# A change to a kernel

A Trainium2 kernel in Tile. Each change is traced through the code before it is run; then its result is given, and at the end why.

## The inputs

From the reference program:

~~~python
D_MODEL = 1024
BATCH = 1
SEQ = 1024
DEPTH = 1
DEC_BATCH = 1
DEC_SEQ = 64
PAST_LEN = 1024
CHUNK = 64
N_HEADS = 16
HEAD_DIM = 64
D_ATT = N_HEADS * HEAD_DIM
D_CONV = D_MODEL
CONV_W = 31
N_PAST_CHUNKS = 8
ATT_PAST = N_PAST_CHUNKS * CHUNK
REL_CLIP = 128
D_FF = 2816
FFN_W = 3
PLE_DIM = 256
N_IN = 2 * D_CONV + 3 * D_ATT + 2 * D_MODEL
SPLITS = [D_CONV, 2 * D_CONV, 2 * D_CONV + D_ATT, 2 * D_CONV + 2 * D_ATT, 2 * D_CONV + 3 * D_ATT]
EPS = 1e-6
NEG_INF = -1e30
kernel_name = "streaming_conformer_hybrid_step"
_first_inputs = setup_inputs
_narrow_inputs = setup_inputs
~~~

The reference program's inputs, by name, type and shape:

~~~text
x_prompt: float32 [1, 1024, 1024]
x_sample: float32 [1, 64, 1024]
p_prompt: float32 [1, 1, 1024, 256]
p_sample: float32 [1, 1, 64, 256]
cache_att_k: float32 [1, 1, 512, 16, 64]
cache_att_v: float32 [1, 1, 512, 16, 64]
state_conv: float32 [1, 1, 30, 1024]
state_ffn_conv: float32 [1, 1, 2, 2816]
norm_mix: float32 [1, 1024]
w_in: float32 [1, 1024, 7168]
conv_dw: float32 [1, 31, 1024]
conv_dw_b: float32 [1, 1024]
conv_ln_g: float32 [1, 1024]
conv_ln_b: float32 [1, 1024]
w_conv_out: float32 [1, 1024, 1024]
rel_table: float32 [1, 16, 257]
w_att_out: float32 [1, 1024, 1024]
b_gate: float32 [1, 2048]
w_out: float32 [1, 1024, 1024]
norm_ffn: float32 [1, 1024]
w_ffn_up: float32 [1, 1024, 5632]
ffn_dw: float32 [1, 3, 2816]
ffn_dw_b: float32 [1, 2816]
w_ffn_down: float32 [1, 2816, 1024]
norm_ple: float32 [1, 1024]
w_ple_gate: float32 [1, 1024, 1024]
w_ple_proj: float32 [1, 256, 1024]
norm_final: float32 [1024]
~~~

## The kernel

This version passes the check below. Parts that the changes do not touch are left out, as marked.

~~~python
from contextlib import ExitStack
import numpy as np
import concourse.bass as bass
import concourse.tile as tile
from concourse import mybir
from concourse._compat import with_exitstack
F32 = mybir.dt.float32
F32R = mybir.dt.float32r
AF = mybir.ActivationFunctionType
ALU = mybir.AluOpType
PSUM = bass.MemoryType.PSUM
DRAM = bass.MemoryType.DRAM
P = 128
D = 1024
KT = 8
SEQ = 1024
SMP = 64
T = SEQ + SMP
DFF = 2816
NF = DFF // P
NH = 16
PAST = 512
CW = 31
EPS = 1e-6
BIG = 1e30
GR = [(0, 384), (384, 384), (768, 320)]
CW_S = 2 * (CW - 1) + SEQ
UW = 1152
CCOL = SEQ + (CW - 1) + SMP
CGR = [(0, 384), (384, 384), (768, CCOL - 768)]
UPW = 2 + SEQ + 2 + SMP
PAIR = 2184
KW = SEQ + PAST + SMP
RATIO = 0.48
PCOLS = {}
_o = 0
for _n, _c in (("norm_mix", 8), ("conv_dw", 8 * CW), ("conv_dw_b", 8), ("conv_ln_g", 8), ("conv_ln_b", 8),
               ("b_gate", 16), ("norm_ffn", 8), ("ffn_dw", NF * 3), ("ffn_dw_b", NF), ("norm_ple", 8),
               ("norm_final", 8), ("state_conv", 8 * (CW - 1)), ("state_ffn", NF * 2)):
    PCOLS[_n] = _o
    _o += _c
NPAR = _o
@with_exitstack
def encoder_step(ctx: ExitStack, tc: tile.TileContext, I, O):
# ... lines 45 to 48 left out
    const = ctx.enter_context(tc.tile_pool(name="const", bufs=1))
    dram = ctx.enter_context(tc.tile_pool(name="dram", bufs=1, space=DRAM))
    wp = ctx.enter_context(tc.tile_pool(name="wp", bufs=2))
    xc = ctx.enter_context(tc.tile_pool(name="xc", bufs=8))
    ap_ = ctx.enter_context(tc.tile_pool(name="pa", bufs=8))
    ident = const.tile([P, P], F32, name="ident")
    cc = const.tile([P, NPAR + 4 * NF + 10], F32, name="cc")
# ... lines 56 to 59 left out
    e_d = dram.tile([NH, 767], F32, name="e_d")
    f_d = [dram.tile([P, 767], F32, name="f_d") for _ in range(NH)]
    a_d = dram.tile([KT, P, 2, T], F32, name="a_d")
    s_d = dram.tile([16, P, T], F32, name="s_d")
    def pc(name, i):
        o = PCOLS[name] + i
        return par[:, o:o + 1]
    units = []
    w_in, w_up, w_down = I["w_in"], I["w_ffn_up"], I["w_ffn_down"]
    ws = {"loaded": 0, "split": 0, "used": 0}
    raws, hls = {}, {}
    bp_ = [None]
    def w_load():
        i = ws["loaded"]
        if i >= len(units):
            return
        src, k, _ = units[i]
        t = wp.tile([P, KT, P], F32, tag="raw", name="raw", bufs=2)
        dma_in(out=t[:, 0:k, :], in_=src)
        raws[i] = t
        ws["loaded"] += 1
    def w_split():
        i = ws["split"]
        if i >= len(units):
            return
        while ws["loaded"] <= i:
            w_load()
        _, k, big = units[i]
        raw = raws.pop(i)
        if big:
            pool, tag = (ap_, "pair") if big == "a" else (bp_[0], "pb")
            hl = pool.tile([P, 2, KT, P], F32R, tag=tag, name="wbig")
        else:
            hl = wp.tile([P, 2, KT, P], F32R, tag="whl", name="whl", bufs=2)
        nc.scalar.activation(out=hl[:, 0, 0:k, :], in_=raw[:, 0:k, :], func=AF.Copy)
        nc.vector.tensor_tensor(out=hl[:, 1, 0:k, :], in0=raw[:, 0:k, :], in1=hl[:, 0, 0:k, :].bitcast(F32),
                                op=ALU.subtract)
        hls[i] = hl
        ws["split"] += 1
    def w_use():
        i = ws["used"]
        while ws["split"] <= i:
            w_split()
        ws["used"] += 1
        return hls.pop(i)
    def w_ahead(n=1):
        while ws["split"] < min(ws["used"] + n, len(units)):
            w_split()
        while ws["loaded"] < min(ws["split"] + 2, len(units)):
            w_load()
    def mm3(ps, hl, rhs, c0, n, K=KT, hook=None, wsel=None):
        wsel = wsel or (lambda hl, s, k: hl[:, s, k, :])
        for k in range(K):
            r = rhs[k]
            nc.tensor.matmul(ps, lhsT=wsel(hl, 0, k), rhs=r[:, 0, c0:c0 + n], start=(k == 0), stop=False)
            nc.tensor.matmul(ps, lhsT=wsel(hl, 0, k), rhs=r[:, 1, c0:c0 + n], start=False, stop=False)
            nc.tensor.matmul(ps, lhsT=wsel(hl, 1, k), rhs=r[:, 0, c0:c0 + n], start=False, stop=(k == K - 1))
            if type(hook) is dict:
                if k in hook:
                    hook[k]()
            elif hook is not None and k == K // 2 - 1:
                hook()
    def split_into(dst, c0, n, src, scale=1.0):
        nc.scalar.activation(out=dst[:, 0, c0:c0 + n], in_=src, func=AF.Copy, scale=scale)
        nc.vector.scalar_tensor_tensor(out=dst[:, 1, c0:c0 + n], in0=src, scalar=scale,
                                       in1=dst[:, 0, c0:c0 + n].bitcast(F32), op0=ALU.mult, op1=ALU.subtract)
    misc = [None]
    def norm_parts(srcs, gain, R, n, dst, c0, tmp, on_dve=(), between=None):
        hn = {}
        for f in range(KT + 1):
            if f < KT:
                if between is not None:
                    between(f)
                hn[f] = tmp()
                nc.vector.scalar_tensor_tensor(out=hn[f][:, 0:n], in0=srcs[f], scalar=pc(gain, f), in1=R[:, 0:n],
                                               op0=ALU.mult, op1=ALU.mult)
                nc.scalar.activation(out=dst[f][:, 0, c0:c0 + n], in_=hn[f][:, 0:n], func=AF.Copy)
            if f >= 1:
                eng = nc.vector if f - 1 in on_dve else nc.gpsimd
                eng.tensor_tensor(out=dst[f - 1][:, 1, c0:c0 + n], in0=hn[f - 1][:, 0:n],
                                  in1=dst[f - 1][:, 0, c0:c0 + n].bitcast(F32), op=ALU.subtract)
    def col_mean(acc_ap, n, name, add_eps, power):
        nt = (n + P - 1) // P
        ps = misc[0].tile([P, 512], F32, tag="m", name="st_ps")
        for t in range(nt):
            nc.tensor.matmul(ps[:, t:t + 1], lhsT=acc_ap[:, t * P:(t + 1) * P], rhs=ones, start=True, stop=True)
        nc.vector.tensor_scalar(out=sv[:, 0:nt], in0=ps[:, 0:nt], scalar1=EPS if add_eps else 0.0, scalar2=None,
                                op0=ALU.add)
        if power:
            nc.gpsimd.tensor_tensor(out=rv[:, 0:nt], in0=sv[:, 0:nt], in1=mhalf[:, 0:nt], op=ALU.pow)
            return rv
        return sv
    def spread(col, n, ps=None):
        nt = (n + P - 1) // P
        if ps is None:
            ps = misc[0].tile([P, 512], F32, tag="m", name="sp_ps")
        for t in range(nt):
            nc.tensor.matmul(ps[:, t * P:(t + 1) * P], lhsT=col[:, t:t + 1].to_broadcast([P, P]), rhs=ident,
                             start=True, stop=True)
        return ps
    with tc.manual_schedule():
# ... lines 161 to 176 left out
        base = {"ga": 0, "gb": 8, "q": 16, "k": 24, "v": 32, "s": 40}
        for kind, i in order_1a:
            units.append((w_in[base[kind] + i], KT, False))
        for f in range(8):
            units.append((I["w_conv_out"][f], KT, False))
        for f in range(8):
            units.append((I["w_att_out"][f], KT, False))
        for f in range(8):
            units.append((I["w_out"][f], KT, "a" if f >= 2 else False))
        chunks = [[0, 1, 2, 3, 4], [5, 6, 7, 8, 9], [10, 11, 12, 13, 14], [15, 16, 17, 18, 19], [20, 21]]
        for ci, ch in enumerate(chunks):
            for i in ch:
                units.append((w_up[i], KT, False))
                units.append((w_up[NF + i], KT, False))
                if ci > 0 and i == (ch[-1] if ci == len(chunks) - 1 else ch[0]):
                    pch = chunks[ci - 1]
                    for f in range(8):
                        units.append((w_down[f][:, pch[0]:pch[-1] + 1, :], len(pch), False))
        for i in chunks[-1]:
            units.append((w_down[:, :, i, :].rearrange("f p c -> p f c"), KT, "b"))
        for f in range(8):
            units.append((I["w_ple_gate"][f], KT, {2: "a", 3: "a", 4: "b", 5: "b"}.get(f, False)))
        hT = [ap_.tile([P, 2, T], F32R, tag="pair", name="hT") for _ in range(KT)]
        xt = [xc.tile([P, CCOL], F32, tag="xc", name="xt") for _ in range(KT)]
        for g, (c0, n) in enumerate(GR):
            for f in range(KT):
                dma_in(out=xt[f][:, c0:c0 + n], in_=I["x"][:, f, c0:c0 + n])
            if g == 0:
                w_load()
                dma_act(out=ident, in_=I["ident"])
                dma_act(out=par, in_=I["par"])
# ... lines 208 to 212 left out
        at = att.enter_context(tc.tile_pool(name="att", bufs=1))
        pjp = att.enter_context(tc.tile_pool(name="pj", bufs=2, space=PSUM))
        ps_s = att.enter_context(tc.tile_pool(name="ps_s", bufs=1, space=PSUM))
        ps_t = att.enter_context(tc.tile_pool(name="ps_t", bufs=1, space=PSUM))
        ps_o = att.enter_context(tc.tile_pool(name="ps_o", bufs=1, space=PSUM))
        ps_m = att.enter_context(tc.tile_pool(name="ps_m", bufs=1, space=PSUM))
        misc[0] = ps_m
        hacc = at.tile([P, UW], F32, tag="lnb", name="hacc")
        hsq = [at.tile([P, KW], F32, tag=f"K{h}", name="hsq") for h in range(2)]
        hd = {}
        def sq_of(g, f):
            n = GR[g][1]
            return hsq[f % 2][:, f // 2 * 384:f // 2 * 384 + n]
        def head_sq(g, f):
            c0, n = GR[g]
            out = hacc[:, c0:c0 + n] if f == 0 else sq_of(g, f)
            nc.scalar.activation(out=out, in_=xt[f][:, c0:c0 + n], func=AF.Square)
        def head_add(g, f, eng):
            c0, n = GR[g]
            eng.tensor_tensor(out=hacc[:, c0:c0 + n], in0=hacc[:, c0:c0 + n],
                              in1=sq_of(g, f), op=ALU.add)
        def head_mean(g):
            hd[g] = col_mean(hacc[:, 384 * g:384 * g + 384], GR[g][1], "mix", True, True)
        def head_spread(g):
            hd[g] = spread(hd[g], GR[g][1], ps_o.tile([P, 512], F32, tag="o", name="hr_ps"))
        def head_parts(g, on_dve, between=None):
            c0, n = GR[g]
            norm_parts([xt[f][:, c0:c0 + n] for f in range(KT)], "norm_mix", hd[g], n, hT, c0,
                       lambda: at.tile([P, 640], F32, tag="s", name="hn", bufs=3), on_dve=on_dve, between=between)
        def head_small():
            rr = at.tile([NH, 257], F32, tag="kst", name="rr")
            dma_in(out=rr, in_=I["rel_rev"])
            et = at.tile([NH, 767], F32, tag="vst", name="et")
            nc.vector.tensor_scalar(out=et[:, 511:767], in0=rr[:, 0:256], scalar1=-1.0, scalar2=None, op0=ALU.mult)
            nc.vector.tensor_scalar(out=et[:, 0:511], in0=rr[:, 0:1].to_broadcast([NH, 511]), scalar1=-1.0,
                                    scalar2=None, op0=ALU.mult)
            dma_st(out=e_d, in_=et)
            bias_rows(0)
        def bias_rows(i):
            for hh in range(2 * i, 2 * i + 2):
                dma_st(out=f_d[hh], in_=e_d[hh:hh + 1, :].to_broadcast([P, 767]))
        bg = []
        debt = [0.0]
        def bg_tick(budget, most):
            debt[0] = min(debt[0] + budget, 2.5)
            while bg and debt[0] > 0 and most > 0:
                cost, fn = bg.pop(0)
                fn()
                debt[0] -= cost
                most -= 1
        c_t = {}
        u_t = {}
        def conv_jobs(f):
            st = {}
            def tap0():
                c_t[f] = xc.tile([P, CCOL], F32, tag="xc", name="c")
                u = u_t[f]
                nc.vector.tensor_scalar(out=c_t[f], in0=u[:, 0:CCOL], scalar1=pc("conv_dw", f * CW),
                                        scalar2=pc("conv_dw_b", f), op0=ALU.mult, op1=ALU.add)
            def tap(j):
                def go():
                    nc.vector.scalar_tensor_tensor(out=c_t[f], in0=u_t[f][:, j:j + CCOL],
                                                   scalar=pc("conv_dw", f * CW + j), in1=c_t[f],
                                                   op0=ALU.mult, op1=ALU.add)
                    if j == CW - 1:
                        u_t.pop(f)
                return go
            bg.append((0.7, tap0))
# ... lines 281 to 284 left out
        def ln_jobs():
            st = {}
            NT = (CCOL + P - 1) // P
            def add(f):
                def go():
                    if f == 1:
                        st["acc"] = xc.tile([P, UW], F32, tag="u", name="lacc", bufs=2)
                        nc.vector.memset(st["acc"][:, CCOL:UW], 0.0)
                    a = c_t[0] if f == 1 else st["acc"][:, 0:CCOL]
                    nc.vector.tensor_tensor(out=st["acc"][:, 0:CCOL], in0=a, in1=c_t[f], op=ALU.add)
                return go
            def mean(power):
                def go():
                    ps = misc[0].tile([P, 512], F32, tag="m", name="st_ps")
# ... lines 299 to 301 left out
                    st["v"] = at.tile([P, 12], F32, tag="lv", name="lv", bufs=3)
                    nc.vector.tensor_scalar(out=st["v"][:, 0:NT], in0=ps[:, 0:NT], scalar1=EPS if power else 0.0,
                                            scalar2=None, op0=ALU.add)
                    if power:
                        r = at.tile([P, 12], F32, tag="lv", name="lr", bufs=3)
                        h = at.tile([P, 12], F32, tag="lv", name="lh", bufs=3)
# ... lines 308 to 311 left out
            def spr(g):
                def go():
                    if g == 0:
                        st["B"] = at.tile([P, UW], F32, tag="lnb", name="lnb")
                    ps = misc[0].tile([P, 512], F32, tag="m", name="sp_ps")
                    for t in range(3):
                        nc.tensor.matmul(ps[:, t * P:(t + 1) * P],
                                         lhsT=st["v"][:, 3 * g + t:3 * g + t + 1].to_broadcast([P, P]), rhs=ident,
                                         start=True, stop=True)
                    nc.scalar.activation(out=st["B"][:, 384 * g:384 * g + 384], in_=ps[:, 0:384], func=AF.Copy)
                return go
            def center(f):
                return lambda: nc.vector.tensor_tensor(out=c_t[f], in0=c_t[f], in1=st["B"][:, 0:CCOL],
                                                       op=ALU.subtract)
            def square(f):
                def go():
                    if f == 0:
                        st["sq"] = xc.tile([P, UW], F32, tag="u", name="lsq", bufs=2)
                    out = st["acc"] if f == 0 else st["sq"]
                    nc.scalar.activation(out=out[:, 0:CCOL], in_=c_t[f], func=AF.Square)
                return go
            def add2(f):
                return lambda: nc.vector.tensor_tensor(out=st["acc"][:, 0:CCOL], in0=st["acc"][:, 0:CCOL],
                                                       in1=st["sq"][:, 0:CCOL], op=ALU.add)
            def scale(f):
                return lambda: nc.vector.tensor_tensor(out=c_t[f], in0=c_t[f], in1=st["B"][:, 0:CCOL], op=ALU.mult)
            def affine(f):
                return lambda: nc.scalar.activation(out=c_t[f], in_=c_t[f], func=AF.Identity,
                                                    scale=pc("conv_ln_g", f), bias=pc("conv_ln_b", f))
            def tanh(f):
                def go():
                    th = st["sq"] if f % 2 else st["acc"]
                    nc.scalar.activation(out=th[:, 0:CCOL], in_=c_t[f], func=AF.Tanh)
                return go
            def silu(f):
                def go():
                    th = st["sq"] if f % 2 else st["acc"]
                    nc.vector.scalar_tensor_tensor(out=c_t[f], in0=th[:, 0:CCOL], scalar=1.0, in1=c_t[f],
                                                   op0=ALU.add, op1=ALU.mult)
                return go
            def wait(t):
                bg.append((t, lambda: None))
            for f in range(1, KT):
                bg.append((1.24, add(f)))
            wait(2.5)
            bg.append((2.0, mean(False)))
            wait(1.0)
            for g in range(3):
# ... lines 360 to 384 left out
        pipe = []
        stages = {"s": [], "t": [], "pv": [], "at": []}
        def head_tiles(i):
            return cur[i]
        def step_S(st):
            i, p, h = st["i"], st["p"], st["h"]
            c = cur[i]
            smp = p == 8
            m = SMP if smp else P
            q0 = P * p
            if smp:
                n, k0, b0 = PAST + SMP, SEQ, 0
            else:
                k0 = max(0, P * p - PAST)
                n = P * p + P - k0
                b0 = 640 - n
            st.update(m=m, n=n, vb=(8 if smp else k0 // P), q0=q0)
            nh, w = (2, n // 2) if n > 512 else (1, n)
            ps = ps_s.tile([P, 2, 512], F32, tag="s", name="s_ps")
            hb = 64 * h
            for x in range(nh):
                a = k0 + x * w
                nc.tensor.matmul(ps[0:m, x, 0:w], lhsT=c["Q"][h][:, q0:q0 + m], rhs=c["K"][h][:, a:a + w],
                                 start=True, stop=False)
                nc.tensor.matmul(ps[0:m, x, 0:w], lhsT=c["QL"][hb:hb + 64, q0:q0 + m],
                                 rhs=c["K"][h][hb:hb + 64, a:a + w], start=False, stop=True)
            s = at.tile([P, 640], F32, tag="s", name="s", bufs=3)
            sm = at.tile([P, 3], F32, tag="sm", name="sm", bufs=6)
# ... lines 413 to 419 left out
        def step_T(st):
            m, n, s = st["m"], st["n"], st["s"]
            nb = (n + P - 1) // P
            ps = ps_t.tile([P, 1024], F32, tag="t", name="t_ps")
# ... lines 424 to 426 left out
            pt = at.tile([P, 640], F32, tag="pt", name="pt", bufs=2)
# ... lines 428 to 434 left out
        def step_PV(st):
            m, n, pt, h = st["m"], st["n"], st["pt"], st["h"]
            c = cur[st["i"]]
            o_ps = ps_o.tile([P, 512], F32, tag="o", name="o_ps")
# ... lines 439 to 445 left out
            if h == 0:
                c["o"] = at.tile([P, P], F32, tag="o", name="o", bufs=2)
# ... lines 448 to 450 left out
        def step_AT(st):
            m = st["m"]
            ps = ps_m.tile([P, 512], F32, tag="m", name="at_ps")
            nc.tensor.transpose(ps[:, 0:m], st["o"][0:m, :], ident[0:m, 0:m])
            aT = at.tile([P, 2, P], F32R, tag="aT", name="aT", bufs=2)
            split_into(aT, 0, m, ps[:, 0:m])
            dma_st(out=a_d[st["i"]][:, :, st["q0"]:st["q0"] + m], in_=aT[:, :, 0:m].bitcast(F32))
# ... lines 458 to 489 left out
        def load_head(i):
            c = cur[i]
            c["bias"] = []
            for h in range(2):
                b = at.tile([P, 640], F32, tag=f"bias{h}", name="bias")
                f0 = f_d[2 * i + h][0, 0:1]
                dma_in(out=b, in_=bass.AP(tensor=f0.tensor, offset=f0.offset + 127, ap=[[766, P], [1, 640]]))
                nc.gpsimd.memset(b[0:64, 576:640], BIG)
                nc.gpsimd.memset(b[64:128, 0:64], BIG)
                c["bias"].append(b)
        def kc_load(i):
            kc_t[i] = at.tile([P, 576], F32, tag="kst", name="kc")
            dma_in(out=kc_t[i][:, 0:PAST], in_=I["k_cache"][i])
        def kv_cache(i):
            c = cur[i]
            kc = kc_t.pop(i)
            for h in range(2):
                a = 64 * h
                nc.scalar.activation(out=c["K"][h][a:a + 64, SEQ:SEQ + PAST], in_=kc[a:a + 64, 0:PAST], func=AF.Copy)
            for h in range(2):
                a, b = (0, 64) if h == 0 else (64, 0)
                kt = c["K"][h]
                nc.vector.tensor_tensor(out=kt[b:b + 64, SEQ:SEQ + PAST], in0=kc[a:a + 64, 0:PAST],
                                        in1=kt[a:a + 64, SEQ:SEQ + PAST].bitcast(F32), op=ALU.subtract)
        kc_t = {}
        def segs(c0, n, base, sbase):
            out = []
            if c0 < SEQ:
                w = min(n, SEQ - c0)
                out.append((0, w, base + c0))
            if c0 + n > SEQ:
                w = c0 + n - SEQ
                out.append((n - w, w, sbase))
            return out
        def job_begin(kind, i):
            hl = w_use()
            if kind == "q":
                cur[i] = {"Q": [at.tile([P, T], F32R, tag=f"Q{h}", name="Q") for h in range(2)],
                          "QL": at.tile([P, T], F32R, tag="QL", name="QL")}
                kc_load(i)
                load_head(i)
            if kind == "k":
                if i < 7:
                    bias_rows(i + 1)
                cur[i]["K"] = [at.tile([P, KW], F32R, tag=f"K{h}", name="K") for h in range(2)]
                kv_cache(i)
            return hl
        def job(kind, i):
            hl = job_begin(kind, i)
            for g in range(3):
                job_group(kind, i, g, hl)
                if g == 0:
                    w_ahead(1)
        def job_group(kind, i, g, hl, hook=None):
                c0, n = GR[g]
                ps_full = pjp.tile([P, 512], F32, tag="pj", name="pj")
                ps = ps_full[:, 0:n]
                mm3(ps, hl, hT, c0, n, hook=tick if hook is None else hook)
                if kind == "gb":
                    if g == 0:
                        while i - 2 in u_t:
                            bg.pop(0)[1]()
                        u = xc.tile([P, UW], F32, tag="u", name="u", bufs=2)
# ... lines 553 to 558 left out
                elif kind == "ga":
# ... lines 560 to 563 left out
                    if g == 2:
                        cst = at.tile([P, 2 * (CW - 1)], F32, tag="cst", name="cst")
# ... lines 566 to 570 left out
                elif kind == "s":
                    sg = at.tile([P, 384], F32, tag="sg", name="sg", bufs=2)
# ... lines 573 to 588 left out
                elif kind == "k":
# ... lines 590 to 601 left out
                    if g == 1:
                        c["kst"] = at.tile([P, 576], F32, tag="kst", name="kst")
# ... lines 604 to 607 left out
                elif kind == "v":
                    c = cur[i]
                    if g == 0:
                        c["v"] = at.tile([P, 13, P], F32, tag="v", name="v")
                        c["vst"] = at.tile([P, T], F32, tag="vst", name="vst")
                        dma_in(out=c["v"][:, 8:12, :], in_=I["v_cache"][i])
                    nc.scalar.activation(out=c["vst"][:, c0:c0 + n], in_=ps, func=AF.Copy)
                    def vt(c=c, c0=c0, n=n, g=g):
                        tp = ps_m.tile([P, 512], F32, tag="m", name="v_ps")
                        nt = 3 if g < 2 else 2
                        for t in range(nt):
                            nc.tensor.transpose(tp[:, t * P:(t + 1) * P], c["vst"][:, c0 + t * P:c0 + (t + 1) * P], ident)
# ... lines 620 to 640 left out
        for nm, w, fac in (("conv_dw", 8 * CW, 0.5), ("conv_ln_g", 8, 0.5), ("conv_ln_b", 8, 0.5),
                           ("b_gate", 16, 0.5), ("state_conv", 8 * (CW - 1), 2.0)):
            o = PCOLS[nm]
            nc.vector.tensor_scalar(out=par[:, o:o + w], in0=par[:, o:o + w], scalar1=fac, scalar2=None, op0=ALU.mult)
        head_spread(0)
        def sums1(f):
            for x in (2 * f, 2 * f + 1):
                if x < KT:
                    head_sq(1, x)
                    if x:
                        head_add(1, x, nc.gpsimd)
        head_parts(0, range(8), sums1)
        def sums2():
            w_split()
            w_load()
            for f in range(KT):
                head_sq(2, f)
                if f:
                    head_add(2, f, nc.gpsimd)
        def norm1():
            head_spread(1)
            head_parts(1, range(8))
        def norm2():
            head_spread(2)
            head_parts(2, (0, 2, 4, 6))
        hb_ = job_begin("gb", 0)
        job_group("gb", 0, 0, hb_, {5: lambda: head_mean(1), 6: sums2})
        ha_ = job_begin("ga", 0)
        job_group("ga", 0, 0, ha_, {2: norm1})
        job_group("gb", 0, 1, hb_, {5: lambda: head_mean(2)})
        job_group("ga", 0, 1, ha_, {2: norm2})
        job_group("gb", 0, 2, hb_, {})
        w_ahead(1)
        job_group("ga", 0, 2, ha_, {})
        head_small()
        xt = None
        for kind, i in order_1a[2:-1]:
            job(kind, i)
        while pipe or stages["t"] or stages["pv"] or stages["at"] or pe_bg or bg:
            tick()
        att.close()
        bp = ctx.enter_context(tc.tile_pool(name="pb", bufs=8, reuse_waits="tile"))
        pj = ctx.enter_context(tc.tile_pool(name="pj2", bufs=6, space=PSUM, reuse_waits="tile"))
        pm = ctx.enter_context(tc.tile_pool(name="pm2", bufs=2, space=PSUM, reuse_waits="tile"))
        misc[0] = pm
        bp_[0] = bp
        def pjt():
            return pj.tile([P, 512], F32, tag="pj", name="pj")
        cs = []
        def cs_split(f):
            t = bp.tile([P, 2, T], F32R, tag="pb", name="cs")
            split_into(t, 0, SEQ, c_t[f][:, 0:SEQ])
            split_into(t, SEQ, SMP, c_t[f][:, CCOL - SMP:CCOL])
            cs.append(t)
        hl = w_use()
        sgl = xc.tile([P, T], F32, tag="u", name="sgl", bufs=2)
        for g, (c0, n) in enumerate(GR):
            ps = pjt()
            mm3(ps[:, 0:n], hl, hT, c0, n)
            if g == 0:
                w_ahead(1)
            for f in range(3 * g, min(3 * g + 3, KT)):
                cs_split(f)
# ... lines 704 to 708 left out
        def load_tg(i):
            if i < 16:
                tg_t[i] = xc.tile([P, T], F32, tag="u", name="tg", bufs=2)
                dma_st(out=tg_t[i], in_=s_d[i])
# ... lines 713 to 715 left out
        def load_ap():
            t = ap_.tile([P, 2, T], F32R, tag="pair", name="aP")
            dma_st(out=t.bitcast(F32), in_=a_d[len(aP)])
            aP.append(t)
        t1 = []
        for f in range(KT):
            hl = w_use()
            tg = tg_t.pop(f)
            t1.append(xc.tile([P, T], F32, tag="xc", name="t1"))
            for g, (c0, n) in enumerate(GR):
                ps = pjt()
                mm3(ps[:, 0:n], hl, cs, c0, n)
                nc.vector.scalar_tensor_tensor(out=t1[f][:, c0:c0 + n], in0=tg[:, c0:c0 + n], scalar=1.0,
                                               in1=ps[:, 0:n], op0=ALU.add, op1=ALU.mult)
                if g == 0:
                    w_ahead(1)
                    load_ap()
            load_tg(f + 2)
        m_p = []
        xr = []
        for f in range(KT):
            hl = w_use()
            tg = tg_t.pop(8 + f)
            mp = bp.tile([P, 2, T], F32R, tag="pb", name="mp")
            m_p.append(mp)
            for g, (c0, n) in enumerate(GR):
                ps = pjt()
                mm3(ps[:, 0:n], hl, aP, c0, n)
                tv, gv = t1[f][:, c0:c0 + n], tg[:, c0:c0 + n]
                nc.vector.scalar_tensor_tensor(out=gv, in0=gv, scalar=1.0, in1=ps[:, 0:n], op0=ALU.add, op1=ALU.mult)
                nc.vector.tensor_tensor(out=tv, in0=tv, in1=gv, op=ALU.add)
                split_into(mp, c0, n, tv, scale=0.5)
                if g == 0:
                    w_ahead(1)
            load_tg(8 + f + 2)
            x = xc.tile([P, T], F32, tag="xc", name="x")
            dma_st(out=x, in_=I["x"][:, f, :])
            xr.append(x)
        later = []
        acc3 = xc.tile([P, UW], F32, tag="u", name="acc3", bufs=2)
        tmp3 = xc.tile([P, UW], F32, tag="u", name="tmp3", bufs=2)
        nc.vector.memset(acc3[:, T:UW], 0.0)
        accs = {g: acc3[:, 384 * g:384 * g + 384] for g in range(3)}
        rot = [0]
        def tmp384():
            rot[0] = (rot[0] + 1) % 3
            return tmp3[:, 384 * rot[0]:384 * rot[0] + 384]
        clk = [0.0]
        def run_later(force=False):
            while later and (force or later[0][0] <= clk[0]):
                later.pop(0)[1]()
        def mmg(*a, K=KT, **kw):
            mm3(*a, K=K, **kw)
            clk[0] += 3 * K * 150
            run_later()
        def resid(f, c0, n, ps, first, g, pre=None):
            xv = xr[f][:, c0:c0 + n]
            nc.vector.tensor_tensor(out=xv, in0=xv, in1=ps if pre is None else pre, op=ALU.add)
            sumsq(f, c0, n, first, g)
        def sumsq(f, c0, n, first, g):
            xv = xr[f][:, c0:c0 + n]
            if first:
                nc.scalar.activation(out=accs[g][:, 0:n], in_=xv, func=AF.Square)
            else:
                sq = tmp384()
                nc.scalar.activation(out=sq[:, 0:n], in_=xv, func=AF.Square)
                nc.vector.tensor_tensor(out=accs[g][:, 0:n], in0=accs[g][:, 0:n], in1=sq[:, 0:n], op=ALU.add)
        def norm_to(g, gain, dst):
            c0, n = GR[g]
            st = {}
            def s1():
                st["rv"] = col_mean(accs[g], n, "n", True, True)
            def s2():
                R = spread(st["rv"], n)
                norm_parts([xr[f][:, c0:c0 + n] for f in range(KT)], gain, R, n, dst, c0, tmp384)
            later.append((clk[0] + 4500, s1))
            later.append((clk[0] + 8500, s2))
        whl = [w_use(), None]
        for f in range(2):
            if f:
                whl[1] = w_use()
            for g, (c0, n) in enumerate(GR):
                ps = pjt()
                mmg(ps[:, 0:n], whl[f], m_p, c0, n)
                resid(f, c0, n, ps[:, 0:n], f == 0, g)
                w_ahead(1 if f == 0 else 1 + 2 * g)
        whl = [w_use() for _ in range(6)]
        for g, (c0, n) in enumerate(GR):
            for f in range(2, KT):
                ps = pjt()
                mmg(ps[:, 0:n], whl[f - 2], m_p, c0, n)
                resid(f, c0, n, ps[:, 0:n], False, g)
            norm_to(g, "norm_ffn", m_p)
            if g == 1:
                w_ahead(2)
        h2 = m_p
        dma_st(out=O["k_keep"], in_=I["k_old"])
        dma_st(out=O["v_keep"], in_=I["v_old"])
        g_t = {}
        def ffn_u_begin(i):
            ut = ap_.tile([P, PAIR], F32, tag="pair", name="ut")
            nc.gpsimd.memset(ut[:, 0:2], 0.0)
            o = PCOLS["state_ffn"] + 2 * i
            nc.gpsimd.tensor_copy(ut[:, 2 + SEQ:4 + SEQ], par[:, o:o + 2])
            return ut
        def ffn_u_evac(ut, ps, c0, n):
            for a, w, d in segs(c0, n, 2, 4 + SEQ):
                nc.scalar.activation(out=ut[:, d:d + w], in_=ps[:, a:a + w], func=AF.Copy)
        def ffn_u_end(i, ut):
            nc.gpsimd.tensor_copy(fst[:, i, 0:2], ut[:, SEQ:SEQ + 2])
            nc.gpsimd.tensor_copy(fst[:, i, 2:4], ut[:, UPW - 2:UPW])
            W = UPW - 2
            t = ut[:, UPW:UPW + W]
            nc.scalar.activation(out=t, in_=ut[:, 0:W], func=AF.Identity, scale=pc("ffn_dw", 3 * i),
                                 bias=pc("ffn_dw_b", i))
            for j in (1, 2):
                nc.vector.scalar_tensor_tensor(out=t, in0=ut[:, j:j + W], scalar=pc("ffn_dw", 3 * i + j), in1=t,
                                               op0=ALU.mult, op1=ALU.add)
            nc.scalar.activation(out=t, in_=t, func=AF.Gelu)
        def ffn_g_evac(i, ut, ps, c0, n):
            gp = g_t[i]
            for a, w, d in segs(c0, n, UPW, UPW + SEQ + 2):
                tv = ut[:, d:d + w]
                nc.vector.tensor_tensor(out=tv, in0=tv, in1=ps[:, a:a + w], op=ALU.mult)
                split_into(gp, c0 + a, w, tv)
        def ffn_pair(i):
            ut = ffn_u_begin(i)
            hu = w_use()
            if i == 0:
                hg = w_use()
                gp = ap_.tile([P, 2, T], F32R, tag="pair", name="gp")
                g_t[i] = gp
                pg = []
                for g in (0, 1):
                    c0, n = GR[g]
                    ps = pjt()
                    mmg(ps[:, 0:n], hu, h2, c0, n)
                    ffn_u_evac(ut, ps, c0, n)
                for g in (0, 1):
                    c0, n = GR[g]
                    ps = pjt()
                    mmg(ps[:, 0:n], hg, h2, c0, n)
                    pg.append(ps)
                c0, n = GR[2]
                ps = pjt()
                mmg(ps[:, 0:n], hu, h2, c0, n)
                ffn_u_evac(ut, ps, c0, n)
                w_ahead(1)
                ffn_u_end(i, ut)
                ps = pjt()
                mmg(ps[:, 0:n], hg, h2, c0, n)
                pg.append(ps)
                for g, (c0, n) in enumerate(GR):
                    ffn_g_evac(i, ut, pg[g], c0, n)
                return
            for g, (c0, n) in enumerate(GR):
                ps = pjt()
                mmg(ps[:, 0:n], hu, h2, c0, n)
                ffn_u_evac(ut, ps, c0, n)
                if g == 0:
                    w_ahead(1)
            ffn_u_end(i, ut)
            g_t[i] = ap_.tile([P, 2, T], F32R, tag="pair", name="gp")
            hg = w_use()
            for g, (c0, n) in enumerate(GR):
                ps = pjt()
                mmg(ps[:, 0:n], hg, h2, c0, n)
                ffn_g_evac(i, ut, ps, c0, n)
                if g == 0:
                    w_ahead(1)
        def ffn_down(ch, extra=None):
            gs = [g_t.pop(i) for i in ch]
            for f in range(KT):
                hl = w_use()
                for g, (c0, n) in enumerate(GR):
                    ps = pjt()
                    mmg(ps[:, 0:n], hl, gs, c0, n, K=len(ch))
                    xv = xr[f][:, c0:c0 + n]
                    nc.vector.tensor_tensor(out=xv, in0=xv, in1=ps[:, 0:n], op=ALU.add)
                    if g == 0:
                        w_ahead(1)
                if extra is not None:
                    next(extra, None)
        pP, wpp, h3 = [], [], []
        def ple_prep():
            praw = bp.tile([P, 2, T], F32, tag="pb", name="praw")
            dma_st(out=praw, in_=I["p"])
            wraw = bp.tile([P, KT, 2, P], F32, tag="pb", name="wraw")
            dma_st(out=wraw, in_=I["w_ple_proj"])
            yield
            for k in range(2):
                t = bp.tile([P, 2, T], F32R, tag="pb", name="pP")
                split_into(t, 0, T, praw[:, k, :])
                pP.append(t)
                yield
            wpp.extend(bp.tile([P, KT, 2, P], F32R, tag="pb", name="wpp") for _ in range(2))
            nc.scalar.activation(out=wpp[0], in_=wraw, func=AF.Copy)
            nc.vector.tensor_tensor(out=wpp[1], in0=wraw, in1=wpp[0].bitcast(F32), op=ALU.subtract)
            yield
        for ci, ch in enumerate(chunks):
            for i in ch:
                ffn_pair(i)
                if ci > 0 and i == (ch[-1] if ci == len(chunks) - 1 else ch[0]):
                    ffn_down(chunks[ci - 1], ple_prep() if ci == len(chunks) - 1 else None)
        dma_st(out=O["ffn_new"], in_=fst)
        gs = [g_t.pop(i) for i in chunks[-1]]
        rows = [w_use() for _ in chunks[-1]]
        h3.extend([ap_.tile([P, 2, T], F32R, tag="pair", name="h3") for _ in range(6)])
        h3.extend([bp.tile([P, 2, T], F32R, tag="pb", name="h3") for _ in range(2)])
        for g, (c0, n) in enumerate(GR):
            for f in range(KT):
                ps = pjt()
                mmg(ps[:, 0:n], rows, gs, c0, n, K=2, wsel=lambda r, s, k, f=f: r[k][:, s, f, :])
                resid(f, c0, n, ps[:, 0:n], f == 0, g)
            norm_to(g, "norm_ple", h3)
            if g == 0:
                w_ahead(1)
        def fin(g):
            c0, n = GR[g]
            st = {}
            def s1():
                st["rv"] = col_mean(accs[g], n, "n", True, True)
            def s2():
                R = spread(st["rv"], n)
                for f in range(KT):
                    xv = xr[f][:, c0:c0 + n]
                    nc.vector.scalar_tensor_tensor(out=xv, in0=xv, scalar=pc("norm_final", f), in1=R[:, 0:n],
                                                   op0=ALU.mult, op1=ALU.mult)
                    dma_in(out=O["y"][:, f, c0:c0 + n], in_=xv)
            later.append((clk[0] + 4500, s1))
            later.append((clk[0] + 8500, s2))
        def ple(f, g, hl):
            c0, n = GR[g]
            ps = pjt()
            mmg(ps[:, 0:n], hl, h3, c0, n)
            p2 = pjt()
            mmg(p2[:, 0:n], None, pP, c0, n, K=2, wsel=lambda _, s, k, f=f: wpp[s][:, f, k, :])
            z = tmp384()
            nc.scalar.activation(out=z[:, 0:n], in_=ps[:, 0:n], func=AF.Tanh, scale=0.5)
            nc.vector.scalar_tensor_tensor(out=z[:, 0:n], in0=z[:, 0:n], scalar=1.0, in1=p2[:, 0:n], op0=ALU.add,
                                           op1=ALU.mult)
            xv = xr[f][:, c0:c0 + n]
            nc.vector.scalar_tensor_tensor(out=xv, in0=z[:, 0:n], scalar=0.5, in1=xv, op0=ALU.mult, op1=ALU.add)
            sumsq(f, c0, n, f == 0, g)
        for f in range(2):
            hl = w_use()
            for g in range(3):
                ple(f, g, hl)
                w_ahead(1 + 2 * f)
        whl = [w_use() for _ in range(6)]
        for g in range(3):
            for f in range(2, KT):
                ple(f, g, whl[f - 2])
            fin(g)
        run_later(force=True)
_OUTS = {
    "y": (P, KT, T), "k_new": (KT, P, 576), "v_new": (KT, P, 576), "k_keep": (448, D), "v_keep": (448, D),
    "conv_new": (P, KT, 60), "ffn_new": (P, NF, 4),
}
def kernel(**inputs):
# ... lines 976 to 978 left out
    def fm(x):
        t = x.reshape(x.shape[0], -1, P)
        return t.transpose(2, 1, 0)
    def wt(w):
        k, n = w.shape
        return w.reshape(k // P, P, n // P, P).transpose(2, 1, 0, 3)
    def pv(v):
        return v.reshape(-1, P).T
# ... lines 987 to 990 left out
    par = np.concatenate([
        pv(a["norm_mix"][0]), fm(a["conv_dw"][0]).reshape(P, -1), pv(a["conv_dw_b"][0]), pv(a["conv_ln_g"][0]),
        pv(a["conv_ln_b"][0]), pv(a["b_gate"][0]), pv(a["norm_ffn"][0]), fm(a["ffn_dw"][0]).reshape(P, -1),
        pv(a["ffn_dw_b"][0]), pv(a["norm_ple"][0]), pv(a["norm_final"]), fm(a["state_conv"][0, 0]).reshape(P, -1),
        fm(a["state_ffn_conv"][0, 0]).reshape(P, -1)], axis=1)
    ins = {
# ... lines 997 to 1002 left out
        "w_out": wt(a["w_out"][0]), "w_ffn_up": wt(a["w_ffn_up"][0]), "w_ffn_down": wt(a["w_ffn_down"][0]),
        "w_ple_gate": wt(a["w_ple_gate"][0]),
        "w_ple_proj": wt(a["w_ple_proj"][0]).transpose(1, 0, 2, 3),
    }
    ins = {f"in_{k}": np.ascontiguousarray(v, dtype=v.dtype) for k, v in ins.items()}
    nc = _bacc.Bacc("TRN2", target_bir_lowering=False, num_devices=1)
    I = {k[3:]: nc.dram_tensor(k, v.shape, mybir.dt.from_np(v.dtype), kind="ExternalInput").ap()
         for k, v in ins.items()}
    O = {k: nc.dram_tensor(f"out_{k}", s, F32, kind="ExternalOutput").ap() for k, s in _OUTS.items()}
# ... lines 1012 to 1019 left out
    fn = o["ffn_new"].transpose(2, 1, 0).reshape(4, DFF)
    hd = (1, 1, PAST, NH, D // NH)
    return (
        np.ascontiguousarray(y[:SEQ])[None], np.ascontiguousarray(y[SEQ:])[None],
        np.ascontiguousarray(kn[:PAST]).reshape(hd), np.ascontiguousarray(vn[:PAST]).reshape(hd),
        np.ascontiguousarray(cn[:30])[None, None], np.ascontiguousarray(fn[:2])[None, None],
        np.concatenate([o["k_keep"], kn[PAST:]], axis=0).reshape(hd),
        np.concatenate([o["v_keep"], vn[PAST:]], axis=0).reshape(hd),
        np.ascontiguousarray(cn[30:])[None, None], np.ascontiguousarray(fn[2:])[None, None],
    )
~~~

## The check

Each version is built for the chip and then run in the instruction-level simulator with its race detector on. The run must end, and the outputs must be finite and agree with the reference within bounds. A version can fail by a data race, a semaphore race, a deadlock, NaN or inf, wrong values, a read of memory that it has not written, or a refusal by the build. The simulator fills memory that was never written with NaN and refuses most reads of bytes that still belong to an earlier tile. Tile gives a tile its slot at its first write; tiles of one tag take their slots in the order in which the code first writes them, while other ready work may be reordered; a deadlock over slots is found when the kernel is built.

## Change 1, to the kernel above

~~~diff
--- before.py
+++ after.py
@@ -124,12 +124,10 @@
         nc.vector.scalar_tensor_tensor(out=dst[:, 1, c0:c0 + n], in0=src, scalar=scale,
                                        in1=dst[:, 0, c0:c0 + n].bitcast(F32), op0=ALU.mult, op1=ALU.subtract)
     misc = [None]
-    def norm_parts(srcs, gain, R, n, dst, c0, tmp, on_dve=(), between=None):
+    def norm_parts(srcs, gain, R, n, dst, c0, tmp, on_dve=()):
         hn = {}
         for f in range(KT + 1):
             if f < KT:
-                if between is not None:
-                    between(f)
                 hn[f] = tmp()
                 nc.vector.scalar_tensor_tensor(out=hn[f][:, 0:n], in0=srcs[f], scalar=pc(gain, f), in1=R[:, 0:n],
                                                op0=ALU.mult, op1=ALU.mult)
@@ -138,6 +136,7 @@
                 eng = nc.vector if f - 1 in on_dve else nc.gpsimd
                 eng.tensor_tensor(out=dst[f - 1][:, 1, c0:c0 + n], in0=hn[f - 1][:, 0:n],
                                   in1=dst[f - 1][:, 0, c0:c0 + n].bitcast(F32), op=ALU.subtract)
+            yield
     def col_mean(acc_ap, n, name, add_eps, power):
         nt = (n + P - 1) // P
         ps = misc[0].tile([P, 512], F32, tag="m", name="st_ps")
@@ -183,7 +182,7 @@
             units.append((I["w_att_out"][f], KT, False))
         for f in range(8):
             units.append((I["w_out"][f], KT, "a" if f >= 2 else False))
-        chunks = [[0, 1, 2, 3, 4], [5, 6, 7, 8, 9], [10, 11, 12, 13, 14], [15, 16, 17, 18, 19], [20, 21]]
+        chunks = [[0, 1, 2, 3, 4], [5, 6, 7, 8, 9], [10, 11, 12, 13, 14], [15, 16, 17], [18, 19, 20, 21]]
         for ci, ch in enumerate(chunks):
             for i in ch:
                 units.append((w_up[i], KT, False))
@@ -192,10 +191,10 @@
                     pch = chunks[ci - 1]
                     for f in range(8):
                         units.append((w_down[f][:, pch[0]:pch[-1] + 1, :], len(pch), False))
-        for i in chunks[-1]:
-            units.append((w_down[:, :, i, :].rearrange("f p c -> p f c"), KT, "b"))
+                        if ci == len(chunks) - 1 and 3 <= f < 7:
+                            units.append((w_down[:, :, ch[f - 3], :].rearrange("f p c -> p f c"), KT, "b"))
         for f in range(8):
-            units.append((I["w_ple_gate"][f], KT, {2: "a", 3: "a", 4: "b", 5: "b"}.get(f, False)))
+            units.append((I["w_ple_gate"][f], KT, "b" if 2 <= f < 6 else False))
         hT = [ap_.tile([P, 2, T], F32R, tag="pair", name="hT") for _ in range(KT)]
         xt = [xc.tile([P, CCOL], F32, tag="xc", name="xt") for _ in range(KT)]
         for g, (c0, n) in enumerate(GR):
@@ -237,8 +236,12 @@
             hd[g] = spread(hd[g], GR[g][1], ps_o.tile([P, 512], F32, tag="o", name="hr_ps"))
         def head_parts(g, on_dve, between=None):
             c0, n = GR[g]
-            norm_parts([xt[f][:, c0:c0 + n] for f in range(KT)], "norm_mix", hd[g], n, hT, c0,
-                       lambda: at.tile([P, 640], F32, tag="s", name="hn", bufs=3), on_dve=on_dve, between=between)
+            it = norm_parts([xt[f][:, c0:c0 + n] for f in range(KT)], "norm_mix", hd[g], n, hT, c0,
+                            lambda: at.tile([P, 640], F32, tag="s", name="hn", bufs=3), on_dve)
+            for f in range(KT + 1):
+                if between is not None:
+                    between(f)
+                next(it)
         def head_small():
             rr = at.tile([NH, 257], F32, tag="kst", name="rr")
             dma_in(out=rr, in_=I["rel_rev"])
@@ -780,16 +783,18 @@
                 sq = tmp384()
                 nc.scalar.activation(out=sq[:, 0:n], in_=xv, func=AF.Square)
                 nc.vector.tensor_tensor(out=accs[g][:, 0:n], in0=accs[g][:, 0:n], in1=sq[:, 0:n], op=ALU.add)
-        def norm_to(g, gain, dst):
+        def norm_to(g, gain, dst, d1=4500, d2=4000, step=0, on_dve=()):
             c0, n = GR[g]
             st = {}
             def s1():
                 st["rv"] = col_mean(accs[g], n, "n", True, True)
             def s2():
                 R = spread(st["rv"], n)
-                norm_parts([xr[f][:, c0:c0 + n] for f in range(KT)], gain, R, n, dst, c0, tmp384)
-            later.append((clk[0] + 4500, s1))
-            later.append((clk[0] + 8500, s2))
+                st["it"] = norm_parts([xr[f][:, c0:c0 + n] for f in range(KT)], gain, R, n, dst, c0, tmp384, on_dve)
+            later.append((clk[0] + d1, s1))
+            later.append((clk[0] + d1 + d2, s2))
+            for f in range(KT + 1):
+                later.append((clk[0] + d1 + d2 + f * step, lambda: next(st["it"])))
         whl = [w_use(), None]
         for f in range(2):
             if f:
@@ -893,10 +898,12 @@
                     xv = xr[f][:, c0:c0 + n]
                     nc.vector.tensor_tensor(out=xv, in0=xv, in1=ps[:, 0:n], op=ALU.add)
                     if g == 0:
-                        w_ahead(1)
+                        w_ahead(1 if extra is None else 2)
                 if extra is not None:
                     next(extra, None)
-        pP, wpp, h3 = [], [], []
+                    if 3 <= f < 7:
+                        rows.append(w_use())
+        pP, wpp, h3, rows = [], [], [], []
         def ple_prep():
             praw = bp.tile([P, 2, T], F32, tag="pb", name="praw")
             dma_st(out=praw, in_=I["p"])
@@ -919,15 +926,15 @@
                     ffn_down(chunks[ci - 1], ple_prep() if ci == len(chunks) - 1 else None)
         dma_st(out=O["ffn_new"], in_=fst)
         gs = [g_t.pop(i) for i in chunks[-1]]
-        rows = [w_use() for _ in chunks[-1]]
-        h3.extend([ap_.tile([P, 2, T], F32R, tag="pair", name="h3") for _ in range(6)])
-        h3.extend([bp.tile([P, 2, T], F32R, tag="pb", name="h3") for _ in range(2)])
+        nk = len(gs)
+        h3.extend(gs)
+        h3.extend([ap_.tile([P, 2, T], F32R, tag="pair", name="h3") for _ in range(KT - nk)])
         for g, (c0, n) in enumerate(GR):
             for f in range(KT):
                 ps = pjt()
-                mmg(ps[:, 0:n], rows, gs, c0, n, K=2, wsel=lambda r, s, k, f=f: r[k][:, s, f, :])
+                mmg(ps[:, 0:n], rows, gs, c0, n, K=nk, wsel=lambda r, s, k, f=f: r[k][:, s, f, :])
                 resid(f, c0, n, ps[:, 0:n], f == 0, g)
-            norm_to(g, "norm_ple", h3)
+            norm_to(g, "norm_ple", h3, 3600 if g < 1 else 4500, 1800, 1500)
             if g == 0:
                 w_ahead(1)
         def fin(g):
@@ -957,11 +964,11 @@
             xv = xr[f][:, c0:c0 + n]
             nc.vector.scalar_tensor_tensor(out=xv, in0=z[:, 0:n], scalar=0.5, in1=xv, op0=ALU.mult, op1=ALU.add)
             sumsq(f, c0, n, f == 0, g)
-        for f in range(2):
-            hl = w_use()
-            for g in range(3):
-                ple(f, g, hl)
-                w_ahead(1 + 2 * f)
+        whl = [w_use() for _ in range(2)]
+        for j, (f, g) in enumerate(((0, 0), (0, 1), (1, 0), (1, 1), (0, 2), (1, 2))):
+            ple(f, g, whl[f])
+            if j >= 2:
+                w_ahead(j - 1)
         whl = [w_use() for _ in range(6)]
         for g in range(3):
             for f in range(2, KT):
~~~

### Trace

1. Hunks in order.
 - `norm_parts` becomes a generator with one `yield` per trip, and `between` goes.
 - The last two chunks become `[15, 16, 17]` and `[18, 19, 20, 21]`.
 - Four row units of `w_down` (tag "pb") are put among the down units, and `w_ple_gate` units 2 to 5 are all tag "pb".
 - `head_parts` drives the generator.
 - `norm_to` queues s1, s2 and nine single steps in `later`, with times `d1`, `d2`, `step`.
 - `ffn_down` uses `w_ahead(2)` when `extra` is given and collects `rows`.
 - `h3` is `gs` plus four new "pair" tiles; K becomes `nk` = 4; `norm_ple` gets step 1500.
 - The first two ple features run in a new order of (f, g).

2. Does the generator end too early? The loop has KT + 1 = 9 trips and yields 9 times. `head_parts` calls `next(it)` 9 times and `norm_to` queues 9 steps, so StopIteration is never reached. `between(8)` is new: `sums1(8)` tests x = 16 and 17 against `if x < KT` and does nothing. `on_dve` arrives as the seventh positional argument, after `tmp`. Each `st` belongs to one call of `norm_to`, so the lambdas find their own iterator. With step 0, `norm_ffn` runs its steps right behind s2, as one block.

3. Do the unit order and use order agree? The units run up 18 to 21, D0, D1, D2, D3, R0, D4, R1, D5, R2, D6, R3, D7, then G0 to G7. `ffn_down` uses D_f and, for f = 3 to 6, then `rows.append(w_use())`. That is the same sequence. Each row unit is [P, 8, 128], and `r[k][:, s, f, :]` with k from 0 to 3 stays in `rows`. `ffn_down` of chunk 3 has K = 3, and its units load 3 blocks.

4. Does "pair" (8 slots) hold? At i = 21 the live tiles are gp 15 to 17, gp 18 to 21 and one ut, which is 8. After the down pass, `gs` holds 4 and the new `h3` tiles take 4. Writing `h3[f]` over `gs[f]` in columns of group g comes after all eight matmuls that read group g, and other groups read other columns. That closes.

5. Does "pb" (8 slots) hold? First writes run praw, wraw, pP0, R0 (split at f = 2), pP1, wpp0, wpp1, R1: eight. R2, at f = 5, needs one release: praw is last read by pP1's split, already issued. R3 takes wraw's slot, last read by wpp[1]. G2 to G5 come after the last row matmul and take the rows' slots.

6. Does `w_ahead(2)` overfill "whl" (2 slots)? At f = 0, g = 0 it splits D1 and D2 while D0 is still read by g = 1 and 2. D2's first write must therefore wait for matmuls written later. Those matmuls need D0, gp 15 to 17 and two "pj" slots out of 6. Earlier tenants of those slots are drained by instructions issued before D2's split. The tensor engine can thus finish D0 while ScalarE waits at D2, and VectorE's queued subtract resumes after it. D3 at f = 1 and G1 at f = 7 have the same form. No cycle follows, given that other ready work proceeds.

7. Now the stepped norm and `tmp384`, whose three slices rotate through `rot[0]`. Trip f takes `hn[f]`, and `hn[f]` is read by the subtract of trip f + 1, after `hn[f + 1] = tmp()`. So at most one other `tmp384()` call may fall between trips f and f + 1. With two, `hn[f + 1]` lands on the slice of `hn[f]`. Is that bound kept?

8. Down phase, with the clock at 0 where g = 0 starts and 3·4·150 = 1800 per `mmg`. Norm 0 is queued at 14400: s2 and trip 0 at 19800, trip 8 at 31800. Each `mmg` advances 1800 against a step of 1500, so at least one trip runs at each call once started, with one `sumsq` slice between calls. The bound holds. Trip 8 runs at clock 32400.
 Norm 1 is queued at 28800: s1 33300, s2 35100, trips 35100 + 1500f. At 43200, the end of g = 2, trip 5 (42600) has run. One `sumsq` follows.

9. Norm 2 is queued at 43200: s1 at 47700, s2 and trip 0 at 49500, then 51000, 52500, 54000, 55500, 57000, and so on. In `ple` the clock adds 3600 for the first `mmg` and 900 for the second, and afterwards it takes `z = tmp384()` and, when f is not 0, `sq = tmp384()`.
 - ple(0,0): clock 46800 runs norm 1 trips 6 and 7; clock 47700 runs trip 8 and s1 of norm 2. Only z is taken.
 - ple(0,1): group 1 is complete. Clock 51300 runs s2, trip 0 and trip 1; clock 52200 runs none. Only z is taken, since `f == 0` is `first`. One slice between trips 1 and 2: kept.
 - ple(1,0): clock 55800 runs trips 2, 3 and 4 (55500); clock 56700 runs none, because trip 5 is due at 57000. Then z and sq are both taken: two slices.
 - ple(1,1): clock 60300 runs trip 5.

10. Put slots on it. Let `hn[4]` be slice a. z is a + 1, sq is a + 2, and `hn[5]` is a + 3, which is a again modulo 3. Trip 5 first writes `hn[5]` into slice a, then issues `in0=hn[4][:, 0:n]` minus `dst[4][:, 0, ...]`. That reads the values of feature block 5. The low half of `h3[4]` over columns 768 to 1087 becomes hn5 − hi(hn4), so high plus low is about hn5.
 Could an order save it? No: the write precedes the read in program order, and tracked dependencies hold exactly that order. The bytes are finite, written and inside the live tile `tmp3`.

11. Does it reach an output? `ple(f, 2, …)` multiplies `h3[4]` group 2 for every f, so the gate for 320 of 1088 positions uses block 5 in place of block 4, an eighth of its input. That passes through Tanh into `xr` and then `y`. The error is far beyond the rounding that the high/low split is there to remove.

12. PSUM check: "m" has 2 slots. R of norm 1 is last read by trip 8 at clock 47700, and s1 of norm 2 is queued behind it; s2 then takes a slot. `fin` comes after (0,2) and (1,2) have moved the clock past 61500, so its entries queue last. No conflict. The Trainium skill says a VectorE instruction may take at most one tensor input from PSUM; the stepped multiply takes only R from there.

13. Weighing: the overcommitted "whl" is the possible earlier fault at the build, but no cycle was found. The overwritten `hn[4]` is certain on every schedule, since it lies in the traced program itself. The forecast is finite but wrong values in `y` for positions 768 and up, prefill tail and sample part both.

Verdict before the run: it gives wrong values (chance of passing: 5 in 100).

### Result

The version read memory that it had not written, or went out of bounds.

~~~text
RuntimeError: Attempt to read data for sbuf tensor h3_17932 (id: 1232) accessed memory that's potentially conflicting with
  - gp_16748 (line 883, id: 1170)
~~~

## Trying a fix

A read of `h3_17932` touched bytes still owned by `gp_16748`, a tile of line 883. Only the four new "pair" tiles can inherit such bytes. Group 2's trips fall due at 49500 + 1500f. `ple(1,1)` runs trips 5, 6 and 7 at clock 60300 and none at 61200; trip 8 is due at 61500. `ple(0,2)` issues its matmuls before `run_later`, so it reads the low half of `h3[7]`, columns 768 to 1087, before trip 8 writes it. The reordered ple loop with step 1500 caused this. Trip 8 must precede `ple(0,2)`, and also the z and sq pair of `ple(1,0)`, which overwrites `hn[4]` (steps 9 and 10). A shorter step for group 2 supplies both. Groups 0 and 1 recount clean.

~~~diff
--- before.py
+++ after.py
@@ -935,5 +935,5 @@
                 mmg(ps[:, 0:n], rows, gs, c0, n, K=nk, wsel=lambda r, s, k, f=f: r[k][:, s, f, :])
                 resid(f, c0, n, ps[:, 0:n], f == 0, g)
-            norm_to(g, "norm_ple", h3, 3600 if g < 1 else 4500, 1800, 1500)
+            norm_to(g, "norm_ple", h3, 3600 if g < 1 else 4500, 1800, 1500 if g < 2 else 800)
             if g == 0:
                 w_ahead(1)
~~~

Group 2's trips fall due from 49500 to 55900: trips 0 to 2 run at 51300, trip 3 at 52200, trips 4 to 7 at 55800 and trip 8 at 56700. Only the z of `ple(0,1)` falls between trips 3 and 4, so no `hn` slice is overwritten, and `h3` is complete before `ple(0,2)`. No tile or slot is added. A race or value fault elsewhere, hidden by the early stop, remains the risk, but the recount found none. Chance of passing: 88 in 100.

The patched version passed the check.

The pass confirms that group 2 is complete before `ple(0, 2)`; it does not test the slice overwrite alone, and the version was not run on a chip. The patch cures both by count. It gives up group 2's 1500 spacing, and the order still rests on the clock. "which overwrites `hn[4]`" is false: `hn[5]` does. "Trip 8 must precede" that pair is also false: trip 7 suffices, as trip 8 takes no slice. The try also blames the reordered loop for the unwritten read. That is false: in the old order `ple(0, 2)` would begin at clock 52200, with trip 8 still due at 61500. The reorder moved that read later, to 61200, and the late last trip is the cause.

## Why change 1 failed

Rule, from the code: `mmg` calls `mm3` first, then advances `clk[0]` and runs `later`, so a step released by a product comes after that product's reads. Before the change the whole norm ran in one `s2`, due 8500 after `norm_to`, so the 9000 of the first two `ple` calls covered it. A chip would be harmed too (not run): the matmul precedes the write in program order and would multiply stale bytes.

The trace in hindsight. Step 9 stopped one call early. It recorded "ple(1,1): clock 60300 runs trip 5" and left out the two trips behind it. `ple(0, 2)` was never tested, though step 12 wrote "moved the clock past 61500", which shows trip 8 still pending when that call begins. Steps 7 to 10 were about `tmp384` slices; step 9 noted that "group 1 is complete" before `ple(0,1)`, but no step asked the same of group 2.

Step 12 also errs: R is last read by trip 7, since trip 8 only subtracts. Step 2 miscounts, without effect: `on_dve` is the eighth positional argument of `norm_parts`, since `tmp` is the seventh.

The overwrite in step 10 stands by recount, but it is finite and does not produce this message. The failing run stopped before any comparison of outputs, and the patched version no longer has the overwrite. Neither run therefore tests step 11's size of the error, and step 13's forecast of finite wrong values in `y` was not what happened.

To carry over. When a block of writes is split into steps released by a traced clock, compare the due time of the last step with the clock at the start of the first reader, counting only releases that precede that reader's instructions.
